# PSUM bank assignment and hand-over semaphores for the seven block products of the first FFN down projection

A Trainium2 kernel in raw Bass, reviewed for correctness before it was run.

## The reference

~~~python
import math
import jax, jax.numpy as jnp
from jax import lax
import numpy as np
D_MODEL = 1024
BATCH = 1
SEQ = 512
DEPTH = 1
CHUNK = 64
MIX_WIDTH = D_MODEL
LRU_WIDTH = MIX_WIDTH // 2
ATT_WIDTH = MIX_WIDTH - LRU_WIDTH
LRU_BLOCKS = 8
LRU_BLOCK_W = LRU_WIDTH // LRU_BLOCKS
CONV_W = 4
LRU_C = 8.0
ATT_HEADS = 8
ATT_HEAD_DIM = ATT_WIDTH // ATT_HEADS
Q_BLOCK = 128
D_FF = -(-8 * D_MODEL // (3 * 256)) * 256
IN_COLS = 2 * LRU_WIDTH + 3 * ATT_WIDTH
EPS = 1e-6
def rms_norm(x, g):
    xf = x.astype(jnp.float32)
    xf = xf * lax.rsqrt(jnp.mean(xf * xf, axis=-1, keepdims=True) + EPS)
    return xf.astype(x.dtype) * g
def causal_depthwise_conv(x, w, b):
    s = x.shape[1]
    xp = jnp.pad(x, ((0, 0), (CONV_W - 1, 0), (0, 0)))
    y = b
    for i in range(CONV_W):
        y = y + xp[:, i:i + s, :] * w[i]
    return y
def block_diag_linear(x, w, b):
    bsz, s, _ = x.shape
    xb = x.reshape(bsz, s, LRU_BLOCKS, LRU_BLOCK_W)
    y = jnp.einsum('bsnc,ncd->bsnd', xb, w) + b
    return y.reshape(bsz, s, LRU_WIDTH)
def rg_lru(x, w_rg, b_rg, w_ig, b_ig, lam):
    r = jax.nn.sigmoid(block_diag_linear(x, w_rg, b_rg).astype(jnp.float32))
    i = jax.nn.sigmoid(block_diag_linear(x, w_ig, b_ig).astype(jnp.float32))
    log_a = -LRU_C * r * jax.nn.softplus(-lam.astype(jnp.float32))
    a = jnp.exp(log_a)
    mult = jnp.sqrt(-jnp.expm1(2.0 * log_a))
    bterm = mult * (i * x.astype(jnp.float32))
    def combine(e1, e2):
        a1, b1 = e1
        a2, b2 = e2
        return a1 * a2, a2 * b1 + b2
    _, h = lax.associative_scan(combine, (a, bterm), axis=1)
    return h.astype(x.dtype)
def stick_breaking_attention(q, k, v):
    bsz, s, h, dh = q.shape
    nb = s // Q_BLOCK
    scale = 1.0 / math.sqrt(dh)
    qb = q.reshape(bsz, nb, Q_BLOCK, h, dh).transpose(1, 0, 2, 3, 4)
    key_pos = jnp.arange(s)
    def one_block(args):
        q_blk, blk = args
        z = jnp.einsum('bqhd,bkhd->bhqk', q_blk, k).astype(jnp.float32) * scale
        t = blk * Q_BLOCK + jnp.arange(Q_BLOCK)
        mask = key_pos[None, :] < t[:, None]
        log_beta = jax.nn.log_sigmoid(z)
        log_1mb = jnp.where(mask, jax.nn.log_sigmoid(-z), 0.0)
        suffix = lax.cumsum(log_1mb, axis=3, reverse=True) - log_1mb
        att = jnp.where(mask, jnp.exp(log_beta + suffix), 0.0)
        return jnp.einsum('bhqk,bkhd->bqhd', att.astype(v.dtype), v)
    out = lax.map(one_block, (qb, jnp.arange(nb)))
    return out.transpose(1, 0, 2, 3, 4).reshape(bsz, s, h, dh)
def first_inputs(seed: int = 0) -> dict:
    key = jax.random.key(seed)
    ks = jax.random.split(key, 20)
    f32 = jnp.float32
    nrm = lambda k, shp, sc: jax.random.normal(k, shp, f32) * sc
    gain = lambda k, shp: 1.0 + 0.05 * jax.random.normal(k, shp, f32)
    x = jax.random.normal(ks[0], (BATCH, SEQ, D_MODEL), f32)
    u = jax.random.uniform(ks[9], (DEPTH, LRU_WIDTH), f32, 0.9, 0.999)
    a0 = u ** (1.0 / LRU_C)
    lru_lambda = jnp.log(a0) - jnp.log1p(-a0)
    return {
        "x": x,
        "norm_mix": gain(ks[1], (DEPTH, D_MODEL)),
        "w_in": nrm(ks[2], (DEPTH, D_MODEL, IN_COLS), D_MODEL ** -0.5),
        "conv_w": nrm(ks[3], (DEPTH, CONV_W, LRU_WIDTH), CONV_W ** -0.5),
        "conv_b": nrm(ks[4], (DEPTH, LRU_WIDTH), 0.01),
        "w_rg": nrm(ks[5], (DEPTH, LRU_BLOCKS, LRU_BLOCK_W, LRU_BLOCK_W), LRU_BLOCK_W ** -0.5),
        "b_rg": nrm(ks[6], (DEPTH, LRU_BLOCKS, LRU_BLOCK_W), 0.01),
        "w_ig": nrm(ks[7], (DEPTH, LRU_BLOCKS, LRU_BLOCK_W, LRU_BLOCK_W), LRU_BLOCK_W ** -0.5),
        "b_ig": nrm(ks[8], (DEPTH, LRU_BLOCKS, LRU_BLOCK_W), 0.01),
        "lru_lambda": lru_lambda,
        "norm_lru_out": gain(ks[10], (DEPTH, LRU_WIDTH)),
        "norm_att_out": gain(ks[11], (DEPTH, ATT_WIDTH)),
        "w_out": nrm(ks[12], (DEPTH, MIX_WIDTH, D_MODEL), MIX_WIDTH ** -0.5),
        "norm_ffn": gain(ks[13], (DEPTH, D_MODEL)),
        "w_ffn_in": nrm(ks[14], (DEPTH, D_MODEL, 2 * D_FF), D_MODEL ** -0.5),
        "w_ffn_out": nrm(ks[15], (DEPTH, D_FF, D_MODEL), D_FF ** -0.5),
        "norm_final": gain(ks[16], (D_MODEL,)),
    }
def first_block(x, norm_mix, w_in, conv_w, conv_b, w_rg, b_rg, w_ig, b_ig, lru_lambda,
              norm_lru_out, norm_att_out, w_out, norm_ffn, w_ffn_in, w_ffn_out, norm_final):
    bsz, s, _ = x.shape
    for l in range(DEPTH):
        h = rms_norm(x, norm_mix[l])
        u = jnp.einsum('bsd,de->bse', h, w_in[l])
        o = 0
        lru_x = u[..., o:o + LRU_WIDTH]; o += LRU_WIDTH
        lru_g = u[..., o:o + LRU_WIDTH]; o += LRU_WIDTH
        q = u[..., o:o + ATT_WIDTH].reshape(bsz, s, ATT_HEADS, ATT_HEAD_DIM); o += ATT_WIDTH
        k = u[..., o:o + ATT_WIDTH].reshape(bsz, s, ATT_HEADS, ATT_HEAD_DIM); o += ATT_WIDTH
        v = u[..., o:o + ATT_WIDTH].reshape(bsz, s, ATT_HEADS, ATT_HEAD_DIM)
        xc = causal_depthwise_conv(lru_x, conv_w[l], conv_b[l])
        hl = rg_lru(xc, w_rg[l], b_rg[l], w_ig[l], b_ig[l], lru_lambda[l])
        y_lru = jax.nn.gelu(lru_g) * hl
        y_att = stick_breaking_attention(q, k, v).reshape(bsz, s, ATT_WIDTH)
        y = jnp.concatenate([rms_norm(y_lru, norm_lru_out[l]),
                             rms_norm(y_att, norm_att_out[l])], axis=-1)
        x = x + jnp.einsum('bse,ed->bsd', y, w_out[l])
        h2 = rms_norm(x, norm_ffn[l])
        gu = jnp.einsum('bsd,df->bsf', h2, w_ffn_in[l])
        x = x + jnp.einsum('bsf,fd->bsd', jax.nn.silu(gu[..., :D_FF]) * gu[..., D_FF:], w_ffn_out[l])
    return rms_norm(x, norm_final)
CONV_WIDTH = D_MODEL // 2
CONV_GROUPS = 8
CONV_K = 3
ATTN_HEADS = 8
HEAD_DIM = 64
ATTN_WIDTH = ATTN_HEADS * HEAD_DIM
N_BRANCH = 2
FFN_HIDDEN = 2816
FFN_CONV_K = 3
IN_SPLITS = (CONV_WIDTH, CONV_WIDTH, CONV_WIDTH, ATTN_WIDTH, ATTN_WIDTH, ATTN_WIDTH, ATTN_HEADS, N_BRANCH * D_MODEL)
IN_WIDTH = sum(IN_SPLITS)
def rms_norm_2(x, g):
    x32 = x.astype(jnp.float32)
    y = x32 * lax.rsqrt(jnp.mean(x32 * x32, axis=-1, keepdims=True) + EPS)
    return y.astype(x.dtype) * g
def causal_dwconv(x, w):
    K = w.shape[0]
    S = x.shape[1]
    xp = jnp.pad(x, ((0, 0), (K - 1, 0), (0, 0)))
    y = xp[:, K - 1:K - 1 + S, :] * w[K - 1]
    for k in range(K - 1):
        y = y + xp[:, k:k + S, :] * w[k]
    return y
def forgetting_attention(q, k, v, log_f):
    B, S, H, hd = q.shape
    scale = 1.0 / np.sqrt(hd).astype(np.float32)
    F = jnp.cumsum(log_f, axis=1).transpose(0, 2, 1)
    qh = q.transpose(0, 2, 1, 3).astype(jnp.float32) * scale
    kh = k.transpose(0, 2, 1, 3).astype(jnp.float32)
    vh = v.transpose(0, 2, 1, 3).astype(jnp.float32)
    nb = S // Q_BLOCK
    q_blocks = qh.reshape(B, H, nb, Q_BLOCK, hd).transpose(2, 0, 1, 3, 4)
    fq_blocks = F.reshape(B, H, nb, Q_BLOCK).transpose(2, 0, 1, 3)
    k_pos = jnp.arange(S)
    def one_block(args):
        q_blk, fq_blk, i = args
        q_pos = i * Q_BLOCK + jnp.arange(Q_BLOCK)
        s = jnp.einsum('bhqd,bhkd->bhqk', q_blk, kh) + fq_blk[..., None] - F[:, :, None, :]
        s = jnp.where(k_pos[None, :] <= q_pos[:, None], s, -jnp.inf)
        p = jax.nn.softmax(s, axis=-1)
        return jnp.einsum('bhqk,bhkd->bhqd', p, vh)
    o = lax.map(one_block, (q_blocks, fq_blocks, jnp.arange(nb)))
    o = o.transpose(1, 0, 3, 2, 4).reshape(B, S, H * hd)
    return o.astype(q.dtype)
def second_inputs(seed: int = 0) -> dict:
    key = jax.random.key(seed)
    ks = jax.random.split(key, 16)
    f32 = jnp.float32
    L = DEPTH
    x = jax.random.normal(ks[0], (BATCH, SEQ, D_MODEL), f32)
    norm_mix_g = 1.0 + 0.02 * jax.random.normal(ks[1], (L, D_MODEL), f32)
    w_in = jax.random.normal(ks[2], (L, D_MODEL, IN_WIDTH), f32) * D_MODEL ** -0.5
    b_f = 2.0 + 0.5 * jax.random.normal(ks[3], (L, ATTN_HEADS), f32)
    b_gate = 0.02 * jax.random.normal(ks[4], (L, N_BRANCH * D_MODEL), f32)
    conv_mix_w = jax.random.normal(ks[5], (L, CONV_K, CONV_WIDTH), f32) * CONV_K ** -0.5
    w_out_conv = jax.random.normal(ks[6], (L, CONV_WIDTH, D_MODEL), f32) * CONV_WIDTH ** -0.5
    w_out_attn = jax.random.normal(ks[7], (L, ATTN_WIDTH, D_MODEL), f32) * ATTN_WIDTH ** -0.5
    w_o = jax.random.normal(ks[8], (L, D_MODEL, D_MODEL), f32) * D_MODEL ** -0.5
    norm_ffn_g = 1.0 + 0.02 * jax.random.normal(ks[9], (L, D_MODEL), f32)
    w_up = jax.random.normal(ks[10], (L, D_MODEL, 2 * FFN_HIDDEN), f32) * D_MODEL ** -0.5
    conv_ffn_w = jax.random.normal(ks[11], (L, FFN_CONV_K, 2 * FFN_HIDDEN), f32) * FFN_CONV_K ** -0.5
    w_down = jax.random.normal(ks[12], (L, FFN_HIDDEN, D_MODEL), f32) * FFN_HIDDEN ** -0.5
    norm_f_g = 1.0 + 0.02 * jax.random.normal(ks[13], (D_MODEL,), f32)
    return {"x": x, "norm_mix_g": norm_mix_g, "w_in": w_in, "b_f": b_f, "b_gate": b_gate,
            "conv_mix_w": conv_mix_w, "w_out_conv": w_out_conv, "w_out_attn": w_out_attn,
            "w_o": w_o, "norm_ffn_g": norm_ffn_g, "w_up": w_up, "conv_ffn_w": conv_ffn_w,
            "w_down": w_down, "norm_f_g": norm_f_g}
def second_block(x, norm_mix_g, w_in, b_f, b_gate, conv_mix_w, w_out_conv, w_out_attn,
              w_o, norm_ffn_g, w_up, conv_ffn_w, w_down, norm_f_g):
    B, S, _ = x.shape
    split_idx = list(np.cumsum(IN_SPLITS)[:-1])
    for l in range(DEPTH):
        h = rms_norm_2(x, norm_mix_g[l])
        proj = h @ w_in[l]
        cb, cc, cin, q, k, v, f_logit, g_logit = jnp.split(proj, split_idx, axis=-1)
        u = causal_dwconv(cc * cin, conv_mix_w[l])
        y_conv = (cb * u) @ w_out_conv[l]
        log_f = jax.nn.log_sigmoid((f_logit + b_f[l]).astype(jnp.float32))
        o = forgetting_attention(q.reshape(B, S, ATTN_HEADS, HEAD_DIM),
                                 k.reshape(B, S, ATTN_HEADS, HEAD_DIM),
                                 v.reshape(B, S, ATTN_HEADS, HEAD_DIM), log_f)
        y_attn = o @ w_out_attn[l]
        gates = jax.nn.sigmoid(g_logit + b_gate[l])
        g_conv, g_attn = jnp.split(gates, 2, axis=-1)
        x = x + (g_conv * y_conv + g_attn * y_attn) @ w_o[l]
        h = rms_norm_2(x, norm_ffn_g[l])
        up = causal_dwconv(h @ w_up[l], conv_ffn_w[l])
        a, b = jnp.split(up, 2, axis=-1)
        x = x + (jax.nn.silu(a) * b) @ w_down[l]
    return rms_norm_2(x, norm_f_g)
def setup_inputs(seed=0):
    out = dict(first_inputs(seed))
    for name, value in second_inputs(seed + 1).items():
        if name != "x":
            out[name + "_2"] = value
    return out
def reference(
    x, norm_mix, w_in, conv_w, conv_b, w_rg, b_rg, w_ig, b_ig, lru_lambda, norm_lru_out,
    norm_att_out, w_out, norm_ffn, w_ffn_in, w_ffn_out, norm_final, norm_mix_g_2, w_in_2, b_f_2,
    b_gate_2, conv_mix_w_2, w_out_conv_2, w_out_attn_2, w_o_2, norm_ffn_g_2, w_up_2,
    conv_ffn_w_2, w_down_2, norm_f_g_2,
):
    x = first_block(
        x, norm_mix, w_in, conv_w, conv_b, w_rg, b_rg, w_ig, b_ig, lru_lambda, norm_lru_out,
        norm_att_out, w_out, norm_ffn, w_ffn_in, w_ffn_out, norm_final,
    )
    return second_block(
        x, norm_mix_g_2, w_in_2, b_f_2, b_gate_2, conv_mix_w_2, w_out_conv_2, w_out_attn_2,
        w_o_2, norm_ffn_g_2, w_up_2, conv_ffn_w_2, w_down_2, norm_f_g_2,
    )
_drawn_inputs = setup_inputs
def setup_inputs(seed=0):
    import zlib
    import numpy as np
    out = dict(_drawn_inputs(seed))
    spreads = {}
    factors = {'b_rg': 8.0,
     'b_ig': 8.0,
     'norm_mix_g_2': 2.859,
     'b_gate_2': 8.0,
     'norm_ffn_g_2': 12.461,
     'norm_f_g_2': 7.704}
    for name, (base, spread) in spreads.items():
        noise = np.random.default_rng([zlib.crc32(name.encode()), seed]).standard_normal(out[name].shape)
        drawn = base * np.exp(spread * noise) if base else spread * noise
        out[name] = __import__('jax').numpy.asarray(drawn.astype(out[name].dtype))
    for name, factor in factors.items():
        out[name] = (out[name] * factor).astype(out[name].dtype)
    return out
~~~

## The kernel before

This version failed with a data race:

~~~text
PsumBankConflict: PSUM bank conflict (core 0): DVE READ(psum) and the earlier PE WRITE(psum) both use PSUM bank 0, partitions 0-31, and nothing orders them: the earlier instruction is PE instruction #2022 and engine DVE is only synchronized with PE instructions through #2004. Two engines may not access one 2048-byte PSUM bank within the same 32-partition quadrant at the same time, reads included and whether or not their bytes overlap (here partitions 0-127 on PE and 0-127 on DVE): the bank is one single-ported RAM per partition and the hardware does not arbitrate. On trn2 the NEFF runs to completion and NRT reports TRAINIUM_NC_ERROR_TYPE_PSUM_COLLISION (NRT_EXEC_COMPLETED_WITH_ERR, code 1004), a colliding read can return corrupted data and a colliding Activation or DVE write is mostly dropped; measured for every pairing of a PE write, an Activation read or write and a DVE read or write in one block, clean across quadrants and across banks. Order the two with a semaphore wait, or put them on different banks. (neuron-cc's scheduler fences such pairs, in a pass concourse does not run; Tile serializes the accesses to each PSUM bank.)
Prior Instruction I-4251 :  PE Matmult out=[dt.float32@psum_set+256:[[4096, 128], [1, 256]]] in=[dt.float32r@part_hi_set+256:[[3072, 128], [1, 256]], dt.float32r@w_lo_set+640:[[4096, 128], [1, 128]]] start_tensor_calc=False stop_tensor_calc=True tile_size=(128, 128) tile_position=(0, 0) 
[cut]
~~~

Parts that the change does not touch are left out, as marked.

~~~python
from contextlib import ExitStack
import concourse.bass as bass
from concourse import mybir
F32 = mybir.dt.float32
F32R = mybir.dt.float32r
BF16 = mybir.dt.bfloat16
ALU = mybir.AluOpType
ACT = mybir.ActivationFunctionType
P = 128
TOKENS = 512
D = 1024
DC = D // P
TB = TOKENS // P
WIDTH = 512
WC = WIDTH // P
HEADS = 8
HD = WIDTH // HEADS
FF = 2816
FC = FF // P
EPS = 1e-6
SCALE = HD ** -0.5
MASKED = -1e30
SLAB = 2048
COLS_A = SLAB // DC
ROWS_B = SLAB // WIDTH
FFN_STEPS = FF // COLS_A
CAUSAL = sum(TOKENS - P * b for b in range(TB))
HALF = TOKENS // 2
KH = FC // 2
KEY_AT = [512, 128, 1024, 0]
QUERY_AT = [896, 1024, 512, 0]
QUERY_ORDER = [3, 2, 0, 1]
ROWS = [("norm_mix", 8), ("norm_ffn", 8), ("norm_final", 8), ("conv_w", 16), ("conv_b", 4), ("b_rg", 4),
        ("b_ig", 4), ("lru_lambda", 4), ("norm_lru_out", 4), ("norm_att_out", 4), ("norm_mix_g_2", 8),
        ("b_gate_2", 16), ("conv_mix_w_2", 12), ("norm_ffn_g_2", 8)]
AT = {}
_n = 0
FIRST_ROWS = ROWS[0][1]
# ... lines 39 to 41 left out
NROWS = _n
LRU_HEAD = 0
EARLY, EARLY_HEAD = 2, 3
TAP_ROWS = 3 * 2 * FC // 2
SLABS = []
HOME = []
def _add(w, kind, k0, nk, c0, nc_, home=None):
    SLABS.append((w, kind, k0, nk, c0, nc_))
    HOME.append(home or ("raw", sum(h[0] == "raw" for h in HOME), 0))
    return len(SLABS) - 1
def _cols_a(w, c0, n):
    first = len(SLABS)
    for j in range(n // COLS_A):
        _add(w, "A", 0, DC, c0 + j * COLS_A, COLS_A)
    return first
def _down(w):
    first = len(SLABS)
    for half in range(2):
        for k0 in range(0, FC, ROWS_B):
            _add(w, "B", k0, min(ROWS_B, FC - k0), half * WIDTH, WIDTH)
    return first
SUBS = [(0, 4), (4, 4), (8, 3)]
PRODUCTS = [("x", 0, (0, 0), (0, 0)),
            ("x", 1, (0, 1), (0, 1)),
            ("raw", 0, (1, 0), (1, 0)),
            ("x", 2, (1, 1), (0, 0)),
            ("y", 0, (1, 1), (1, 0)),
            ("y", 1, (0, 1), (0, 1)),
            ("x", 3, (1, 0), (1, 1))]
N_PARTS = len(PRODUCTS) * len(SUBS)
PRODUCT_BANK = [0, 2, 0, 4, 2, 6, 0]
MIX2_ORDER = [4, 5, 6, 7, 0, 1, 2, 3]
def _seven(w):
    first = len(SLABS)
    for place, stage, (kh, nh), _ in PRODUCTS:
        for j, (k0, nk) in enumerate(SUBS):
            _add(w, "B", kh * KH + k0, nk, nh * WIDTH, WIDTH, (place, j, stage) if place != "raw" else None)
    return first
S_LX = _cols_a("w_in", 0, WIDTH)
S_LG = _cols_a("w_in", WIDTH, WIDTH)
S_Q = _cols_a("w_in", 2 * WIDTH, WIDTH)
S_K = _cols_a("w_in", 3 * WIDTH, WIDTH)
S_V = _add("w_in", "B", 0, ROWS_B, 4 * WIDTH, WIDTH)
_add("w_in", "B", ROWS_B, ROWS_B, 4 * WIDTH, WIDTH)
S_OUT_LRU = _add("w_out", "B", 0, WC, 0, WIDTH)
_add("w_out", "B", 0, WC, WIDTH, WIDTH)
S_OUT_ATT = _add("w_out", "B", WC, WC, 0, WIDTH)
_add("w_out", "B", WC, WC, WIDTH, WIDTH)
S_FFN = len(SLABS)
for _i in range(FFN_STEPS):
    _add("w_ffn_in", "A", 0, DC, _i * COLS_A, COLS_A)
    _add("w_ffn_in", "A", 0, DC, FF + _i * COLS_A, COLS_A)
S_DOWN = _seven("w_ffn_out")
F_AT = 6 * WIDTH
S_K2 = _cols_a("w_in_2", 4 * WIDTH, WIDTH)
S_Q2 = _cols_a("w_in_2", 3 * WIDTH, WIDTH)
S_F2 = _add("w_in_2", "A", 0, DC, F_AT, P)
S_V2 = _add("w_in_2", "B", 0, ROWS_B, 5 * WIDTH, WIDTH)
_add("w_in_2", "B", ROWS_B, ROWS_B, 5 * WIDTH, WIDTH)
S_CC = _cols_a("w_in_2", WIDTH, WIDTH)
S_CIN = _cols_a("w_in_2", 2 * WIDTH, WIDTH)
S_CB = _cols_a("w_in_2", 0, WIDTH)
S_GC = _cols_a("w_in_2", F_AT + HEADS, D)
S_OC2 = _add("w_out_conv_2", "B", 0, WC, 0, WIDTH)
_add("w_out_conv_2", "B", 0, WC, WIDTH, WIDTH)
S_GA = _cols_a("w_in_2", F_AT + HEADS + D, D)
# ... lines 108 to 110 left out
S_UP = len(SLABS)
# ... lines 112 to 115 left out
N_SLABS = len(SLABS)
DOWN_SLABS = (N_SLABS - S_DOWN2) // 2
GROUP = []
# ... lines 119 to 138 left out
EVICTED_BEFORE = [sum(_shares_count(k) for k in range(g)) for g in range(GROUP[-1] + 1)]
def freed(g):
# ... lines 141 to 145 left out
    if S_DOWN <= s < S_K2:
        return "src_ready", src_count(C_MIX2 + (WC if s == S_DOWN else 2 * WC) - 1)
    if S_GC <= s < S_OC2:
        return "gate_pre", 2 * (s - S_GC + 1)
    if S_GA <= s < S_OA2:
        return "gate_pre", DC + 2 * (s - S_GA + 1)
    if S_O2 <= s < S_UP:
        return "src_ready", src_count(C_UP2 + 2 * (s - S_O2) + 1)
    if S_UP <= s < S_DOWN2:
        return "up_scaled", 2 * (s - S_UP + 1)
# ... lines 156 to 160 left out
SQ_FIRST = [0, 8, 12, 16, 24, 25, 40]
SQ_DONE = [8, 12, 16, 24, 39, 40, 48]
RSTD_AT = [0, 1, 2, 0, 1, 2, 0]
TURN = [0, 1, 2, 3, 5, 4, 6]
def two_blocks(nc, t, out):
    with ExitStack() as ctx:
        def sb(name, shape, dt=F32, where=None):
            return (where or ctx).enter_context(nc.sbuf_tensor(name, shape, dt))
        def sem(name):
            return ctx.enter_context(nc.semaphore(name))
        xT = sb("xT", [P, DC, TOKENS])
        raw = sb("raw", [P, 2, SLAB])
        w_hi = sb("w_hi", [P, 2, SLAB], F32R)
# ... lines 174 to 200 left out
        hid = sb("hid", [P, FC, TOKENS], F32, scope)
        part_hi = sb("part_hi", [P, 3, 4 * HALF], F32R, scope)
        part_lo = sb("part_lo", [P, 3, 4 * HALF], F32R, scope)
        x_buf = [sb("x_buf0", [P, SLAB], F32, scope), sb("x_buf1", [P, SLAB], F32, scope),
                 nc.alloc_sbuf_tensor_at("x_buf2", [P, 3 * WIDTH], F32, offset=act_base)]
# ... lines 206 to 267 left out
        psum = ctx.enter_context(nc.psum_tensor("psum", [P, 8, TOKENS], F32))
# ... lines 269 to 277 left out
        bd_zeroed = sem("bd_zeroed")
        const_bf = sem("const_bf")
        row_read = sem("row_read")
        par_done, par_ready = sem("par_done"), sem("par_ready")
        decay_ready = sem("decay_ready")
        lam_abs, lam_exp = sem("lam_abs"), sem("lam_exp")
        x_turned = sem("x_turned")
        w_hi_ready, w_lo_ready = sem("w_hi_ready"), sem("w_lo_ready")
        slab_done = sem("slab_done")
        evicted = sem("evicted")
        src_ready = sem("src_ready")
        act_hi_ready, act_lo_ready = sem("act_hi_ready"), sem("act_lo_ready")
        sq_ready, sq_summed = sem("sq_ready"), sem("sq_summed")
        ssq_done, root_done, rstd_ready = sem("ssq_done"), sem("root_done"), sem("rstd_ready")
        dve_step = sem("dve_step")
        act_step = sem("act_step")
        conv_done, gates_done, gate_read, tanh_done = sem("conv_done"), sem("gates_done"), sem("gate_read"), sem("tanh_done")
        root_t_done, gelu_done = sem("root_t_done"), sem("gelu_done")
        row_turned = sem("row_turned")
        lg_ready = sem("lg_ready")
        lru_scaled = sem("lru_scaled")
        v_half, v_read = sem("v_half"), sem("v_read")
        early_done, early_read = sem("early_done"), sem("early_read")
        z_done, z_abs, z_log, soft_ready = sem("z_done"), sem("z_abs"), sem("z_log"), sem("soft_ready")
        soft_hi_ready, soft_lo_ready = sem("soft_hi_ready"), sem("soft_lo_ready")
        suffix_done, att_ready, pv_done = sem("suffix_done"), sem("att_ready"), sem("pv_done")
        ffn_gate, ffn_silu = sem("ffn_gate"), sem("ffn_silu")
        ffn_up, ffn_hidden = sem("ffn_up"), sem("ffn_hidden")
        hid_hi_ready, hid_lo_ready = sem("hid_hi_ready"), sem("hid_lo_ready")
        sum_made, part_hi_ready, part_lo_ready = sem("sum_made"), sem("part_hi_ready"), sem("part_lo_ready")
        product_kept, corner_done, quarter_done = sem("product_kept"), sem("corner_done"), sem("quarter_done")
        xn_sq, xn_mean = sem("xn_sq"), sem("xn_mean")
        f_abs = sem("f_abs")
        ms2_ready, f_pre, f_exp, f_ln, f_sum = sem("ms2_ready"), sem("f_pre"), sem("f_exp"), sem("f_ln"), sem("f_sum")
        f_parts = sem("f_parts")
        negf_done, negf_ready = sem("negf_done"), sem("negf_ready")
        gate_pre, gate_ready = sem("gate_pre"), sem("gate_ready")
        s_done, s_max, p_exp, p_ready2, pt_done, pt_ready = sem("s_done"), sem("s_max"), sem("p_exp"), sem("p_ready2"), sem("pt_done"), sem("pt_ready")
        pv2_done = sem("pv2_done")
        up_scaled, up_tap, up_conv, up_silu = sem("up_scaled"), sem("up_tap"), sem("up_conv"), sem("up_silu")
        up_mid = sem("up_mid")
        up_hidden, up_hi, up_lo = sem("up_hidden"), sem("up_hi"), sem("up_lo")
        rows_done, xn_gained, xn_scaled = sem("rows_done"), sem("xn_gained"), sem("xn_scaled")
        xn_inverse = sem("xn_inverse")
        xn_turned, xn_ready, xn_sum, xn_root, xn_out, stored = sem("xn_turned"), sem("xn_ready"), sem("xn_sum"), sem("xn_root"), sem("xn_out"), sem("stored")
        def col(name, j, n=P):
            return par[0:n, AT[name] + j:AT[name] + j + 1]
        def tap_col(tap, chunk):
            return par[:, bass.ds(chunk + (NROWS + tap * 2 * FC), 1)]
        def home(s, n):
            place, at, _ = HOME[s]
            if place == "raw":
                return raw[:, at % 2, 0:n]
            return (x_buf if place == "x" else y_buf)[at][:, 0:n]
        def landed(s, step=0):
            place, at, stage = HOME[s]
            if place == "raw":
                return raw_in[at % 2], 16 * (at // 2 + 1 + step)
            if stage == 0:
                return (x_chain if place == "x" else y_chain)[at], 16
            return (x_added if place == "x" else y_added)[at], 16 * stage
        def quarter(n):
            kh, th = PRODUCTS[n // 3][3]
            k0, nk = SUBS[n % 3]
            return hid[:, kh * KH + k0:kh * KH + k0 + nk, th * HALF:(th + 1) * HALF]
        def part_view(x, n):
            nk = SUBS[n % 3][1]
            return x[:, n % 3, 0:nk * HALF].rearrange("p (k n) -> p k n", k=nk)
        block = ctx.enter_context(nc.Block())
        @block.sync
# ... lines 348 to 467 left out
        def _(act):
            A = nc.scalar.activation
# ... lines 470 to 485 left out
            def split_act(q, hi, src, gain, free=None):
                act.wait_ge(src_ready, src_count(q))
                if free is not None:
                    act.wait_ge(slab_done, free)
# ... lines 490 to 499 left out
            for c in range(DC):
                split_act(C_MIX + c, act_hi[:, c], xT[:, c], col("norm_mix", c))
                square(xT[:, c])
            split_w(1)
            root(N_MIX, psum[:, bank_of(0) + 3])
# ... lines 505 to 510 left out
            for s in range(0, S_V + 1):
# ... lines 512 to 518 left out
                if 2 <= s < 2 + WC:
# ... lines 520 to 522 left out
                    if c >= 2:
                        act.wait_ge(src_ready, C_LRU + c - 1)
                    A(gate_t[:, c % 2], psum[:, b + 2], ACT.Sigmoid, bias=col("b_rg", c)).then_inc(act_step, 1)
                    A(gate_i[:, c % 2], psum[:, b + 3], ACT.Sigmoid, bias=col("b_ig", c)).then_inc(gate_read, 1)
# ... lines 527 to 532 left out
                if 4 <= s < 4 + WC:
                    act.wait_ge(src_ready, C_LRU + s - 3)
                    square(lx[:, s - 4])
            nc.scalar.preload_act_table_set("natural_log_exp_and_others")
# ... lines 537 to 545 left out
            def att_operand(c):
                act.wait_ge(src_ready, C_ATT + c + 1)
                square(yatt[:, c])
                split_act(C_ATT + c, act_hi[:, WC + c], yatt[:, c], col("norm_att_out", c), S_V + 2)
# ... lines 550 to 595 left out
            def keep_product(bank, dst):
                A(dst.rearrange("p a n -> p (a n)"), psum[:, bank:bank + 2].rearrange("p a n -> p (a n)"),
                  ACT.Copy).then_inc(product_kept, 1)
            def mix2_operand(pos):
                c = MIX2_ORDER[pos]
# ... lines 601 to 733 left out
        def _(dve):
            V = nc.vector
# ... lines 736 to 747 left out
            def split_w(s, i=None):
# ... lines 749 to 753 left out
                V.tensor_tensor(w_lo[:, s % 2, 0:n], home(s, n), w_hi[:, s % 2, 0:n].bitcast(F32),
                                ALU.subtract).then_inc(w_lo_ready, 1)
            def split_act(q, hi, lo, src, gain=None):
                dve.wait_ge(act_hi_ready, q + 1)
# ... lines 758 to 774 left out
            for c in range(DC):
                dve.wait_ge(x_turned, c + 1)
                V.tensor_copy(xT[:, c], psum[:, c]).then_inc(src_ready, 1)
                if c == 0:
                    dve.wait_ge(par_ready, 1)
                else:
                    split_act(C_MIX + c - 1, act_hi[:, c - 1], act_lo[:, c - 1], xT[:, c - 1], col("norm_mix", c - 1))
            split_act(C_MIX + DC - 1, act_hi[:, DC - 1], act_lo[:, DC - 1], xT[:, DC - 1], col("norm_mix", DC - 1))
            split_w(1)
            def decay_rate():
# ... lines 785 to 816 left out
            def lru(c):
# ... lines 818 to 832 left out
                dve.wait_ge(gelu_done, c + 1)
                V.tensor_tensor(lx[:, c], lru_rc[:, :], lg[:, c], ALU.mult).then_inc(src_ready, 1)
                dve.wait_ge(src_ready, C_LRU + c + 1)
            inverse(N_MIX)
            for s in range(S_LX, S_V):
# ... lines 838 to 869 left out
            def log_part(h):
# ... lines 871 to 878 left out
                V.tensor_tensor(soft_lo[:, h % 2, P:], soft[:, h % 2, P:], soft_hi[:, h % 2, P:].bitcast(F32),
                                ALU.subtract).then_inc(soft_lo_ready, 1)
            def att_out(c):
                dve.wait_ge(pv_done, 2 * c + 2)
                V.tensor_copy(yatt[:, c], psum[:, 0]).then_inc(src_ready, 1)
            dve.wait_ge(v_half, 1)
            for b in (2, 3):
# ... lines 886 to 896 left out
            for h in range(HEADS):
# ... lines 898 to 900 left out
                if h > EARLY_HEAD and early_part(h - 1) and early_part(h - 1)[1]:
                    m = early_part(h - 1)[0]
                    dve.wait_ge(early_done, m + 1)
                    V.tensor_tensor(xT[:, m], psum[:, 1], xT[:, m], ALU.add).then_inc(early_read, 1)
                if 1 < h + 1 < HEADS:
                    log_part(h + 1)
# ... lines 907 to 915 left out
            for s in (S_OUT_LRU, S_OUT_LRU + 1):
                finished(s)
                for m in range(EARLY if s == S_OUT_LRU else 0, 4):
                    c = 4 * (s % 2) + m
                    ins = V.tensor_tensor(xT[:, c], bank(s, m), xT[:, c], ALU.add)
                    mark(ins) if m < 3 else free(ins)
                split_w(s + 2)
# ... lines 923 to 925 left out
            for s in (S_OUT_ATT, S_OUT_ATT + 1):
                finished(s)
                for m in range(4):
# ... lines 929 to 931 left out
                    settle()
                    V.tensor_tensor(xT[:, c], xT[:, c], tmp[:, m % 2], ALU.add).then_inc(src_ready, 1)
                    dve.wait_ge(src_ready, src_count(C_FFN + c))
                    if m:
                        split_act(C_FFN + c - 1, act_hi[:, c - 1], act_lo[:, c - 1], xT[:, c - 1], col("norm_ffn", c - 1))
                split_act(C_FFN + c, act_hi[:, c], act_lo[:, c], xT[:, c], col("norm_ffn", c))
                split_w(s + 2)
            inverse(N_FFN)
# ... lines 940 to 954 left out
            def split_part(n):
# ... lines 956 to 958 left out
                V.tensor_tensor(part_view(part_lo, n), quarter(n), part_view(part_hi, n).bitcast(F32),
                                ALU.subtract).then_inc(part_lo_ready, 1)
            with dve.Fori(0, FFN_STEPS - 1) as i:
                ffn_step(i, lambda: split_w(S_FFN + 2, i), lambda: split_w(S_FFN + 3, i))
            def last_gate():
                split_w(S_DOWN)
                for n in range(3):
                    split_part(n)
            ffn_step(FFN_STEPS - 1, last_gate, lambda: split_w(S_DOWN + 1))
            def block_of(kh, th, j):
                k0, nk = SUBS[j]
                return hid[:, kh * KH + k0:kh * KH + k0 + nk, th * HALF:(th + 1) * HALF]
            def make_sum(n):
                j = n % 3
                k0a, k0b, k1a, k1b = block_of(0, 0, j), block_of(0, 1, j), block_of(1, 0, j), block_of(1, 1, j)
                if n >= 3:
                    dve.wait_ge(sum_made, n - 2 if n < 9 else n - 5)
                dst, one, two = ((k0b, k0b, k1b), (k0a, k0a, k0b), (k1a, k1a, k0a), (k0b, k1b, k0a))[n // 3]
                V.tensor_tensor(dst, one, two, ALU.subtract).then_inc(sum_made, 1)
            def product(p):
                b = PRODUCT_BANK[p]
                return psum[:, b:b + 2].rearrange("p a (m n) -> p (a m) n", n=HALF)
            def kept(n):
                return tmp[:, n:n + 2].rearrange("p a (m n) -> p (a m) n", n=HALF)
            rest, p1, p5 = kept(4), kept(0), kept(2)
            xq = [[xT[:, nh * WC:(nh + 1) * WC, th * HALF:(th + 1) * HALF] for nh in range(2)] for th in range(2)]
            for n in range(N_PARTS - 1):
                if n < 12:
                    make_sum(n)
                finished(S_DOWN + n)
                split_w(S_DOWN + n + 2)
                split_part(n + 3)
                if n == 8:
                    V.tensor_tensor(xq[0][0], product(2), xq[0][0], ALU.add).then_inc(corner_done, 1)
                if n == 11:
                    dve.wait_ge(product_kept, 2)
                    mark(V.tensor_tensor(rest, product(3), p1, ALU.subtract))
                    mark(V.tensor_tensor(xq[1][1], xq[1][1], p5, ALU.add))
                    settle()
                    mark(V.tensor_tensor(xq[0][1], xq[0][1], rest, ALU.add))
                if n == 14:
                    settle()
                    mark(V.tensor_tensor(xq[0][1], product(4), xq[0][1], ALU.add))
                if n == 17:
                    mark(V.tensor_tensor(rest, product(5), rest, ALU.add))
                    settle()
                    mark(V.tensor_tensor(xq[1][0], xq[1][0], rest, ALU.subtract))
                    settle()
                    for m in range(WC):
                        V.tensor_tensor(xT[:, WC + m, HALF:], xT[:, WC + m, HALF:], rest[:, m], ALU.add).then_inc(src_ready, 1)
                if n in (18, 19):
                    for pos in range(2 * (n - 18), 2 * (n - 18) + 2):
                        c = MIX2_ORDER[pos]
                        dve.wait_ge(src_ready, src_count(C_MIX2 + pos))
                        split_act(C_MIX2 + pos, act_hi[:, c], act_lo[:, c], xT[:, c], gain_both[:, c:c + 1])
            for m in range(WC):
                pos = WC + m
                if m < 3:
                    dve.wait_ge(quarter_done, m + 1)
                else:
                    finished(S_K2 - 1)
                V.tensor_tensor(xT[:, m, HALF:], psum[:, m // 2, m % 2 * HALF:(m % 2 + 1) * HALF], xT[:, m, HALF:], ALU.add).then_inc(src_ready, 1)
                dve.wait_ge(src_ready, src_count(C_MIX2 + pos))
                if m:
                    split_act(C_MIX2 + pos - 1, act_hi[:, m - 1], act_lo[:, m - 1], xT[:, m - 1], gain_both[:, m - 1:m])
            split_act(C_MIX2 + DC - 1, act_hi[:, WC - 1], act_lo[:, WC - 1], xT[:, WC - 1], gain_both[:, WC - 1:WC])
            split_w(S_K2 + 1)
            dve.wait_ge(ssq_done, N_MIX2 + 1)
            mark(V.tensor_scalar(R(N_MIX2), bank(S_K2, 2), EPS, None, ALU.mult))
            settle()
            V.tensor_tensor(R(N_MIX2), bank(S_K2, 3), R(N_MIX2), ALU.add).then_inc(ms2_ready, 1)
            inverse(N_MIX2)
            both = R(N_MIX2)
            n_gate = 0
            for s in range(S_K2, S_OA2 - 1):
                finished(s)
                c0 = (s - S_K2) % 2 * 2 if s < S_V2 else (s - S_CC) % 2 * 2
                if s == S_F2:
                    free(V.tensor_tensor(fsum[:, 0], psum[0:HEADS, bank_of(GROUP[s])], rstd[0:HEADS, RSTD_AT[N_MIX2]], ALU.mult))
                    settle()
                    V.tensor_scalar(fsum[:, 0], fsum[:, 0], f_bias[:, 0:1], None, ALU.add).then_inc(f_pre, 1)
                elif s < S_V2:
                    for j in range(2):
                        if s < S_Q2:
                            ins = V.tensor_tensor(k2[:, c0 + j], bank(s, j), both, ALU.mult)
                        else:
                            ins = V.scalar_tensor_tensor(q2[:, c0 + j], bank(s, j), SCALE, both, ALU.mult, ALU.mult)
                    free(ins)
                elif s < S_CC:
                    if s > S_V2:
                        dve.wait_ge(row_turned, 2)
                        mark(V.tensor_copy(small[:, 52:52 + TB], psum[:, bank_of(GROUP[S_Q2]) + 3, 0:TB]))
# ... lines 1051 to 1075 left out
                if s == S_F2:
                    dve.wait_ge(f_ln, 1)
                    mark(V.scalar_tensor_tensor(fsum[:, 1], fsum[:, 0], 0.0, fsum[:, 1], ALU.min, ALU.subtract))
                    mark(V.memset(tmp[0:HEADS, 5], 1.0))
                    settle()
                    V.tensor_tensor_scan(fsum[:, 0], tmp[0:HEADS, 5], fsum[:, 1], 0.0, ALU.mult, ALU.subtract).then_inc(f_sum, 1)
                    dve.wait_ge(f_sum, 1)
                    V.tensor_copy(f_split[:, 0], fsum[:, 0]).then_inc(f_parts, 1)
                    dve.wait_ge(f_parts, 1)
                    V.tensor_tensor(f_split[:, 1], fsum[:, 0], f_split[:, 0].bitcast(F32), ALU.subtract).then_inc(f_parts, 1)
                if s == S_K2:
                    inverse(N_FINAL)
                if S_K2 <= s < S_K2 + 4:
                    for c in (2 * (s - S_K2), 2 * (s - S_K2) + 1):
                        dve.wait_ge(sq_ready, SQ_DONE[N_MIX2])
                        mark(V.scalar_tensor_tensor(xT[:, c], xT[:, c], col("norm_final", c), R(N_FINAL), ALU.mult, ALU.mult))
                if S_CIN <= s < S_CB:
                    settle()
# ... lines 1094 to 1107 left out
                if S_CB <= s < S_GC:
                    settle()
                    for j in range(2):
                        c = c0 + j
                        V.tensor_tensor(conv_u[:, c], conv_u[:, c], tmp[:, 4 + j], ALU.mult).then_inc(src_ready, 1)
                    dve.wait_ge(src_ready, src_count(C_Z2 + c0 + 1))
                if S_CB < s <= S_CB + 2:
                    for c in range(2 * (s - S_CB - 1), 2 * (s - S_CB)):
# ... lines 1116 to 1151 left out
            for s in range(S_OA2, S_O2):
# ... lines 1153 to 1155 left out
                for m in range(4):
# ... lines 1157 to 1159 left out
                    settle()
                    V.tensor_tensor(gc[:, c], gc[:, c], tmp[:, m], ALU.add).then_inc(src_ready, 1)
                    dve.wait_ge(src_ready, src_count(C_M2 + c))
                    if m:
                        split_act(C_M2 + c - 1, m_hi[:, c - 1], m_lo[:, c - 1], gc[:, c - 1])
                split_act(C_M2 + c, m_hi[:, c], m_lo[:, c], gc[:, c])
                split_w(s + 2)
            for s in range(S_O2, S_UP):
                finished(s)
                for j in range(2):
                    c = 2 * (s - S_O2) + j
                    V.tensor_tensor(xT[:, c], bank(s, j), xT[:, c], ALU.add).then_inc(src_ready, 1)
                split_w(s + 2)
                dve.wait_ge(src_ready, src_count(C_UP2 + c))
                for c in (c - 1, c):
                    split_act(C_UP2 + c, act_hi[:, c], act_lo[:, c], xT[:, c], col("norm_ffn_g_2", c))
            inverse(N_FFN2)
            with dve.Fori(0, FFN_STEPS) as i:
# ... lines 1178 to 1200 left out
                for j in range(2):
# ... lines 1202 to 1204 left out
                    V.tensor_tensor(hid_lo[:, at].rearrange("p a n -> p (a n)"), tmp[:, j],
                                    hid_hi[:, at].rearrange("p a n -> p (a n)").bitcast(F32),
                                    ALU.subtract).then_inc(hid_lo_ready, 1)
                dve.wait_ge(hid_lo_ready, 2 * i + 2)
            def add_rows(s, n):
# ... lines 1210 to 1248 left out
        def _(pe):
# ... lines 1250 to 1260 left out
            def wait_w(s, i=None):
                pe.wait_ge(w_lo_ready, s + 1 + (0 if i is None else 2 * i))
            def product(dst, stationary, moving, first, last):
                mm(dst, stationary[0], moving[0], start=first, stop=False)
                mm(dst, stationary[0], moving[1], start=False, stop=False)
# ... lines 1266 to 1271 left out
            def slab_a(s, q=None, i=None, part=act_part, order=range(DC)):
                wait_w(s, i)
                b = bank_of(GROUP[s])
                for pos, k in enumerate(order):
                    if q is not None:
                        pe.wait_ge(act_lo_ready, q + pos + 1)
                    for j in range(SLABS[s][5] // P):
                        ins = product(psum[:, b + j], w_part(s, k, j * P, P), part(k), pos == 0, pos == DC - 1)
                ins.then_inc(slab_done, 1)
            def slab_b(s, part, q=None, order=(0, 1, 2, 3), before_last=None):
# ... lines 1282 to 1286 left out
                for m in order:
                    if m == order[-1] and before_last is not None:
                        before_last()
                    for k in range(WC):
                        ins = product(psum[:, b + m], w_part(s, k, m * P, P), part(k), k == 0, k == WC - 1)
                ins.then_inc(slab_done, 1)
            def slab_v(s, part, before=lambda k: None):
# ... lines 1294 to 1297 left out
                for k in range(ROWS_B):
                    before(k)
                    for tb in range(TB):
                        ins = product(psum[:, b + tb], act_part(ROWS_B * part + k, tb * P, P), w_part(s, k, 0, WIDTH),
                                      part == 0 and k == 0, part == 1 and k == ROWS_B - 1)
                ins.then_inc(slab_done, 1)
# ... lines 1304 to 1324 left out
            for s in range(S_V):
                if s == 0:
                    pe.wait_ge(src_ready, 2)
                    pe.wait_ge(const_bf, 6)
                if s == S_Q:
# ... lines 1330 to 1391 left out
            def values_kq(h):
                pe.wait_ge(att_ready, 2 * h + 2)
                if h >= 2 and h % 2 == 0:
                    pe.wait_ge(src_ready, C_ATT + h // 2)
                values(h, att, v, 0).then_inc(pv_done, 1)
            pe.wait_ge(gate_read, WC)
# ... lines 1398 to 1404 left out
            for tb in (2, 3, 0, 1):
# ... lines 1406 to 1408 left out
                for k in range(ROWS_B):
                    ins = product(psum[:, bank_of(GROUP[S_V]) + tb], act_part(ROWS_B + k, tb * P, P), w_part(S_V + 1, k, 0, WIDTH),
                                  False, k == ROWS_B - 1)
                if tb == 3:
# ... lines 1413 to 1416 left out
            for h in range(1, HEADS):
# ... lines 1418 to 1424 left out
                if early_part(h):
# ... lines 1426 to 1431 left out
                    for k in (k0, k0 + 1):
                        ins = product(psum[:, 1], w_part(S_OUT_LRU, k, m * P, P), act_part(k), k == 0, k == WC - 1)
                    if k0:
                        ins.then_inc(early_done, 1)
            pe.wait_ge(att_ready, 2 * HEADS)
            values_kq(HEADS - 1)
            slab_b(S_OUT_LRU, act_part, q=C_LRU, order=range(EARLY, 4))
            pe.wait_ge(src_ready, C_ATT + WC)
            sum_squares(N_ATT, 0)
            pe.wait_ge(early_read, EARLY)
# ... lines 1442 to 1456 left out
            def down_rows(s_down, between):
                for s in range(s_down, s_down + 2 * DOWN_SLABS):
# ... lines 1459 to 1463 left out
                    for k in range(SLABS[s][3]):
# ... lines 1465 to 1467 left out
                        for m in range(4):
                            if s < N_SLABS - 1:
                                ins = product(psum[:, b + m], (hid_hi[:, n, m * P:(m + 1) * P], hid_lo[:, n, m * P:(m + 1) * P]),
                                              w_part(s, k, 0, WIDTH), n == 0, n == FC - 1)
                    if s == N_SLABS - 1:
                        for m in range(TB):
                            for k in range(SLABS[s][3]):
                                n = SLABS[s][2] + k
                                ins = product(psum[:, b + m], (hid_hi[:, n, m * P:(m + 1) * P], hid_lo[:, n, m * P:(m + 1) * P]),
                                              w_part(s, k, 0, WIDTH), False, n == FC - 1)
                            ins.then_inc(rows_done, 1)
                    else:
                        ins.then_inc(slab_done, 1)
                        between(s)
            up(S_FFN, C_FFN, N_FFN)
            def seven_product(n, k, m):
                at, slot = PRODUCT_BANK[n // 3], n % 3
                dst = psum[:, at + m // 2, m % 2 * HALF:(m % 2 + 1) * HALF]
                fresh = n % 3 == 0 and n // 3 not in (2, 4) and k == 0 and m % 2 == 0
                hi, lo = (x[:, slot, k * HALF:(k + 1) * HALF] for x in (part_hi, part_lo))
                wh, wl = w_part(S_DOWN + n, k, m * P, P)
                mm(dst, wh, hi, start=fresh, stop=False, skip_group_check=True)
                mm(dst, wh, lo, start=False, stop=False, skip_group_check=True)
                return mm(dst, wl, hi, start=False, stop=True, skip_group_check=True)
            pe.wait_ge(ffn_gate, 2 * FFN_STEPS)
            for n in range(N_PARTS):
                wait_w(S_DOWN + n)
                pe.wait_ge(part_lo_ready, n + 1)
                if n == 6:
                    pe.wait_ge(product_kept, 1)
                if n == 9:
                    pe.wait_ge(ffn_up, 2 * FFN_STEPS)
                if n == 12:
                    pe.wait_ge(product_kept, 2)
                if n == 18:
                    pe.wait_ge(corner_done, 1)
                nk = SUBS[n % 3][1]
                if n < N_PARTS - 1:
                    for k in range(nk):
                        for m in range(4):
                            ins = seven_product(n, k, m)
                else:
                    for m in range(4):
                        for k in range(nk):
                            ins = seven_product(n, k, m)
                        if m < 3:
                            ins.then_inc(quarter_done, 1)
                ins.then_inc(slab_done, 1)
            for s in list(range(S_K2, S_V2)) + list(range(S_CC, S_OA2 - 1)):
                if s == S_OC2:
                    pe.wait_ge(negf_ready, HEADS)
                if S_OC2 <= s < S_GA:
                    slab_b(s, lambda k: (z_hi[:, k], z_lo[:, k]), q=C_Z2)
                    continue
                wait_banks(GROUP[s])
                slab_a(s, **(dict(q=C_MIX2, order=MIX2_ORDER) if s == S_K2 else {}))
                if s == S_K2:
                    sum_squares(N_FINAL, bank_of(GROUP[s]) + 2)
                    sum_squares(N_MIX2, bank_of(GROUP[s]) + 3)
                if s == S_Q2:
                    pe.wait_ge(rstd_ready, TURN[N_MIX2] + 1)
                    turn_row(rstd[:, RSTD_AT[N_MIX2]], bank_of(GROUP[s]) + 3)
                if s == S_V2 - 1:
                    pe.wait_ge(row_turned, 2)
                    slab_v(S_V2, 0)
                    slab_v(S_V2 + 1, 1)
# ... lines 1534 to 1570 left out
            for j in range(2):
                for k in range(DC):
                    if j == 0 and k == WC:
                        wait_freed(GROUP[s - 1])
                        scores_qk(0)
                    ins = product(psum[:, bank_of(GROUP[s]) + j], w_part(s, k, j * P, P), act_part(k), k == 0, k == DC - 1)
            ins.then_inc(slab_done, 1)
            turn_probs(0)
            scores_qk(1)
            def branch_part(m):
# ... lines 1581 to 1583 left out
                for k in range(WC - 1):
                    product(psum[:, bank_of(GROUP[S_OA2]) + m], w_part(S_OA2, k, m * P, P), act_part(WC + k), k == 0, False)
            for h in range(1, HEADS):
                if h + 1 < HEADS:
# ... lines 1588 to 1600 left out
            for m in (1, 2, 3, 0):
                for k in range(WC - 1 if m else 0, WC):
                    ins = product(psum[:, bank_of(GROUP[S_OA2]) + m], w_part(S_OA2, k, m * P, P), act_part(WC + k), k == 0, k == WC - 1)
            ins.then_inc(slab_done, 1)
            slab_b(S_OA2 + 1, lambda k: act_part(WC + k))
# ... lines 1606 to 1608 left out
            def turn_x(s):
# ... lines 1610 to 1616 left out
                for tb in range(2):
                    for c in range(DC):
                        ins = nc.tensor.transpose(psum[:, 2 * tb + c // 4, (c % 4) * P:(c % 4 + 1) * P],
                                                  xT[:, c, (2 * k + tb) * P:(2 * k + tb + 1) * P], ident[:])
                ins.then_inc(xn_turned, 1)
            assert bank_of(GROUP[S_DOWN2]) == 4
            up(S_UP, C_UP2, N_FFN2)
            down_rows(S_DOWN2, turn_x)
NAMES = ["x", "norm_mix", "w_in", "conv_w", "conv_b", "w_rg", "b_rg", "w_ig", "b_ig", "lru_lambda", "norm_lru_out",
# ... lines 1626 to 1628 left out
def kernel(**inputs):
# ... lines 1630 to 1634 left out
    for name in NAMES:
        a = np.ascontiguousarray(inputs[name])
        arrays[f"in_{name}"] = a
        tensors[name] = nc.dram_tensor(f"in_{name}", a.shape, mybir.dt.from_np(a.dtype), kind="ExternalInput").ap()
    out = nc.dram_tensor("out", (1, TOKENS, D), F32, kind="ExternalOutput").ap()
# ... lines 1640 to 1643 left out
~~~

## The change

The first FFN's down projection is computed as seven half-size block products, each held in a pair of PSUM banks. The change moves the early products onto the banks freed by the gate half of the last FFN step, so that TensorE can start while VectorE is still evicting the up half. The product that later lands on the up half's banks waits for `ffn_up`. The last product reuses the fourth product's banks after `rest_begun`, which leaves banks 4-7 clear for the following projection.

~~~diff
--- before.py
+++ after.py
@@ -68,9 +68,9 @@
             ("y", 0, (1, 1), (1, 0)),
             ("y", 1, (0, 1), (0, 1)),
             ("x", 3, (1, 0), (1, 1))]
 N_PARTS = len(PRODUCTS) * len(SUBS)
-PRODUCT_BANK = [0, 2, 0, 4, 2, 6, 0]
+PRODUCT_BANK = [4, 6, 4, 0, 6, 2, 0]
 MIX2_ORDER = [4, 5, 6, 7, 0, 1, 2, 3]
 def _seven(w):
     first = len(SLABS)
     for place, stage, (kh, nh), _ in PRODUCTS:
@@ -304,9 +304,9 @@
         ffn_gate, ffn_silu = sem("ffn_gate"), sem("ffn_silu")
         ffn_up, ffn_hidden = sem("ffn_up"), sem("ffn_hidden")
         hid_hi_ready, hid_lo_ready = sem("hid_hi_ready"), sem("hid_lo_ready")
         sum_made, part_hi_ready, part_lo_ready = sem("sum_made"), sem("part_hi_ready"), sem("part_lo_ready")
-        product_kept, corner_done, quarter_done = sem("product_kept"), sem("corner_done"), sem("quarter_done")
+        product_kept, rest_begun, quarter_done = sem("product_kept"), sem("rest_begun"), sem("quarter_done")
         xn_sq, xn_mean = sem("xn_sq"), sem("xn_mean")
         f_abs = sem("f_abs")
         ms2_ready, f_pre, f_exp, f_ln, f_sum = sem("ms2_ready"), sem("f_pre"), sem("f_exp"), sem("f_ln"), sem("f_sum")
         f_parts = sem("f_parts")
@@ -988,12 +988,13 @@
                 finished(S_DOWN + n)
                 split_w(S_DOWN + n + 2)
                 split_part(n + 3)
                 if n == 8:
-                    V.tensor_tensor(xq[0][0], product(2), xq[0][0], ALU.add).then_inc(corner_done, 1)
+                    mark(V.tensor_tensor(xq[0][0], product(2), xq[0][0], ALU.add))
                 if n == 11:
                     dve.wait_ge(product_kept, 2)
-                    mark(V.tensor_tensor(rest, product(3), p1, ALU.subtract))
+                    V.tensor_tensor(rest, product(3), p1, ALU.subtract).then_inc(rest_begun, 1)
+                    dve.wait_ge(rest_begun, 1)
                     mark(V.tensor_tensor(xq[1][1], xq[1][1], p5, ALU.add))
                     settle()
                     mark(V.tensor_tensor(xq[0][1], xq[0][1], rest, ALU.add))
                 if n == 14:
@@ -1016,9 +1017,10 @@
                 if m < 3:
                     dve.wait_ge(quarter_done, m + 1)
                 else:
                     finished(S_K2 - 1)
-                V.tensor_tensor(xT[:, m, HALF:], psum[:, m // 2, m % 2 * HALF:(m % 2 + 1) * HALF], xT[:, m, HALF:], ALU.add).then_inc(src_ready, 1)
+                V.tensor_tensor(xT[:, m, HALF:], psum[:, PRODUCT_BANK[6] + m // 2, m % 2 * HALF:(m % 2 + 1) * HALF],
+                                xT[:, m, HALF:], ALU.add).then_inc(src_ready, 1)
                 dve.wait_ge(src_ready, src_count(C_MIX2 + pos))
                 if m:
                     split_act(C_MIX2 + pos - 1, act_hi[:, m - 1], act_lo[:, m - 1], xT[:, m - 1], gain_both[:, m - 1:m])
             split_act(C_MIX2 + DC - 1, act_hi[:, WC - 1], act_lo[:, WC - 1], xT[:, WC - 1], gain_both[:, WC - 1:WC])
@@ -1499,9 +1501,9 @@
                     pe.wait_ge(ffn_up, 2 * FFN_STEPS)
                 if n == 12:
                     pe.wait_ge(product_kept, 2)
                 if n == 18:
-                    pe.wait_ge(corner_done, 1)
+                    pe.wait_ge(rest_begun, 1)
                 nk = SUBS[n % 3][1]
                 if n < N_PARTS - 1:
                     for k in range(nk):
                         for m in range(4):
~~~

## The check

The check is the build for the chip, then a run in the instruction-level simulator with its race detector on. The run must end, and the outputs must be finite and agree with the reference within bounds. The ways it can end:

A. it passes
B. a data race: two accesses to the same memory (SBUF, PSUM or DRAM) that nothing orders, a PSUM bank conflict among them
C. a semaphore race: a wait that different increments can meet, or an increment or clear that is not ordered with a wait and can change what the wait sees
D. deadlock or hang: instructions wait on each other for ever, whether the build finds the cycle, the simulator stops, or the run times out
E. NaN or inf turns up in an output or on the way
F. wrong values: finite, but they differ from the reference by more than the check allows
G. a read of memory that was never written or still holds another tile's data, or an access out of bounds
H. the build refuses the kernel: no space, an operand or instruction that the hardware rules do not allow, or a check of the builder such as low-precision accumulation
I. the chip stops the program with an error

## The review, before the run

**Where the old conflict was.** The reported write is at `psum+256`, with `part_hi+256` and `w_lo+640`. That is slot 0, k=1, m=1, the 18th matmul of its slab, and DVE was synchronized exactly 18 PE instructions earlier. This fits n=0 writing bank 0 while DVE evicts the last up slab. Counting one group per slab, with each V pair as one group, puts `S_FFN` at group 13. The gate is then on banks 4-5 and up on 0-1.

**New banks `[4, 6, 4, 0, 6, 2, 0]`, product by product.**
- Product 0 uses 4-5, and `pe.wait_ge(ffn_gate, 2 * FFN_STEPS)` covers the gate eviction. Safe.
- Product 1 uses 6-7. Their earlier readers precede `ffn_gate`. Safe.
- Product 2 accumulates on 4-5 after `product_kept` 1. It shares a bank with product 0, as `fresh` requires.
- Product 3 uses 0-1 at n=9, after `ffn_up`. Safe.
- Product 4 accumulates on 6-7 after `product_kept` 2. It matches product 1.
- Product 5 starts fresh on 2-3, idle since the FFN began. Safe.
- Product 6 starts fresh on 0-1 after `pe.wait_ge(rest_begun, 1)`. The only reader of product 3 carries that increment. Safe.

**DVE reads beside the next PE slab.**
- n=8 reads 4-5 while PE writes 0-1.
- n=11 reads 0-1 while PE writes 6-7.
- n=14 reads 6-7 while PE writes 2-3.
- n=17 reads 2-3 while PE writes 0-1.

All four pairs are disjoint.

**Next projection.** The assertion that `S_DOWN2` is on bank 4, with 50 groups between, puts `S_K2` on bank 4. Its first write needs `act_lo_ready` from n=18, after DVE has read products 2 and 4. `S_K2 + 1` on bank 0 needs `split_w(S_K2 + 1)`, which follows every product 6 read.

**Zero regions.** `fresh` fires at m=0 and m=2 with k=0, once per bank. The odd quarter finds its bits clear and overwrites. Safe.

**Semaphores.** `rest_begun` gets one increment and has two waits at 1. DVE reaches it without needing PE past n=11, so there is no cycle. `mark` at n=8 replaces `corner_done`, whose only visible waiter is gone.

**Not visible.** The calls of `keep_product` are cut. A literal bank 0 or 2 there would copy the wrong product. The parameter suggests `PRODUCT_BANK` is passed.

**Least trusted place: the last slab, n=20.** PE runs m outermost and does `ins.then_inc(quarter_done, 1)` after each of the first three quarters. The destination is `psum[:, at + m // 2, m % 2 * HALF:...]` with `at` = 0:
- m=0 is bank 0, columns 0-255.
- m=1 is bank 0, columns 256-511.
- m=2 and m=3 share bank 1 in the same way.

After the increment for m=0, PE goes straight on to nine matmuls (nk=3, three each) into the other half of bank 0. No wait stands between them.

DVE does `dve.wait_ge(quarter_done, m + 1)` and then reads `psum[:, PRODUCT_BANK[6] + m // 2, ...]`. For m=0 that is bank 0 on all 128 partitions, ordered only after PE's m=0 matmuls. The m=1 writes are unordered with this read in both directions.

The m=2 read against the m=3 writes in bank 1 has the same shape. The m=1 read is safe, because PE has moved to bank 1. The m=3 read is safe through `finished(S_K2 - 1)`.

The Trainium skill's PSUM page says two engines on one bank and 32-partition quadrant collide even at disjoint columns. The earlier tool message says the same: "whether or not their bytes overlap". The bank swap leaves this pair where it was, since product 6 was already on bank 0; the n=0 conflict simply came first. DVE may arrive late in practice, but the detector judges by ordering, and `quarter_done >= 1` does not cover m=1.

A repair would signal once per bank, after m=1 and at the end, or put each quarter in its own bank.

Chances: A 6%, B 84%, C 1%, D 2%, E 1%, F 4%, G 1%, H 1%, I 0%.

Forecast: B

## The result

The version failed with a data race.

~~~text
RaceCondition: Single-core race (core 0)
WRITE(tmp) without proper synchronization with prior op READ(tmp) which is DVE instruction #342, but this WRITE is only synchronized with DVE instructions through #341.
Prior Instruction I-2095 : DVE TensorTensor out=[dt.float32@xT_set+2816:[[4096, 128], [1, 256]]] in=[dt.float32@xT_set+2816:[[4096, 128], [1, 256]], dt.float32@tmp_set+2304:[[3072, 128], [1, 256]]] op=AluOpType.add  update:S[src_ready]++1
Current Instruction I-925 : ACT Activation wait:S[sq_summed]>=23 out=[dt.float32@tmp_set+2048:[[3072, 128], [1, 512]]] in=[dt.float32@xT_set+2048:[[4096, 128], [1, 512]], 0, 1, 0] func=ActivationFunctionType.Square  update:S[sq_ready]++1
~~~

## The repair

A later version passed the same check. Against the failing version:

~~~diff
--- before.py
+++ after.py
@@ -299,19 +299,19 @@
         v_half, v_read = sem("v_half"), sem("v_read")
         early_done, early_read = sem("early_done"), sem("early_read")
         z_done, z_abs, z_log, soft_ready = sem("z_done"), sem("z_abs"), sem("z_log"), sem("soft_ready")
         soft_hi_ready, soft_lo_ready = sem("soft_hi_ready"), sem("soft_lo_ready")
         suffix_done, att_ready, pv_done = sem("suffix_done"), sem("att_ready"), sem("pv_done")
         ffn_gate, ffn_silu = sem("ffn_gate"), sem("ffn_silu")
         ffn_up, ffn_hidden = sem("ffn_up"), sem("ffn_hidden")
         hid_hi_ready, hid_lo_ready = sem("hid_hi_ready"), sem("hid_lo_ready")
         sum_made, part_hi_ready, part_lo_ready = sem("sum_made"), sem("part_hi_ready"), sem("part_lo_ready")
-        product_kept, rest_begun, quarter_done = sem("product_kept"), sem("rest_begun"), sem("quarter_done")
+        product_kept, rest_begun, half_done = sem("product_kept"), sem("rest_begun"), sem("half_done")
         xn_sq, xn_mean = sem("xn_sq"), sem("xn_mean")
         f_abs = sem("f_abs")
         ms2_ready, f_pre, f_exp, f_ln, f_sum = sem("ms2_ready"), sem("f_pre"), sem("f_exp"), sem("f_ln"), sem("f_sum")
         f_parts = sem("f_parts")
         negf_done, negf_ready = sem("negf_done"), sem("negf_ready")
         gate_pre, gate_ready = sem("gate_pre"), sem("gate_ready")
         s_done, s_max, p_exp, p_ready2, pt_done, pt_ready = sem("s_done"), sem("s_max"), sem("p_exp"), sem("p_ready2"), sem("pt_done"), sem("pt_ready")
         pv2_done = sem("pv2_done")
         up_scaled, up_tap, up_conv, up_silu = sem("up_scaled"), sem("up_tap"), sem("up_conv"), sem("up_silu")
@@ -592,18 +592,20 @@
                 made = {1: 0, 3: 3, 4: 6, 5: 9}.get(n // 3)
                 if made is not None:
                     act.wait_ge(sum_made, made + n % 3 + 1)
                 A(part_view(part_hi, n), quarter(n), ACT.Copy).then_inc(part_hi_ready, 1)
             def keep_product(bank, dst):
                 A(dst.rearrange("p a n -> p (a n)"), psum[:, bank:bank + 2].rearrange("p a n -> p (a n)"),
                   ACT.Copy).then_inc(product_kept, 1)
             def mix2_operand(pos):
                 c = MIX2_ORDER[pos]
+                if pos == 0:
+                    act.wait_ge(src_ready, src_count(C_MIX2 + WC - 1))
                 split_act(C_MIX2 + pos, act_hi[:, c], xT[:, c], gain_both[:, c:c + 1])
                 square(xT[:, c])
                 square(xT[:, c], col("norm_final", c))
             with act.Fori(0, FFN_STEPS - 1) as i:
                 split_w(S_FFN + 2, i)
                 silus(i)
                 split_w(S_FFN + 3, i)
                 act.wait_ge(ffn_hidden, 2 * i + 2)
             split_w(S_DOWN)
@@ -1008,21 +1010,21 @@
                     for m in range(WC):
                         V.tensor_tensor(xT[:, WC + m, HALF:], xT[:, WC + m, HALF:], rest[:, m], ALU.add).then_inc(src_ready, 1)
                 if n in (18, 19):
                     for pos in range(2 * (n - 18), 2 * (n - 18) + 2):
                         c = MIX2_ORDER[pos]
                         dve.wait_ge(src_ready, src_count(C_MIX2 + pos))
                         split_act(C_MIX2 + pos, act_hi[:, c], act_lo[:, c], xT[:, c], gain_both[:, c:c + 1])
             for m in range(WC):
                 pos = WC + m
-                if m < 3:
-                    dve.wait_ge(quarter_done, m + 1)
-                else:
+                if m == 0:
+                    dve.wait_ge(half_done, 1)
+                if m == 2:
                     finished(S_K2 - 1)
                 V.tensor_tensor(xT[:, m, HALF:], psum[:, PRODUCT_BANK[6] + m // 2, m % 2 * HALF:(m % 2 + 1) * HALF],
                                 xT[:, m, HALF:], ALU.add).then_inc(src_ready, 1)
                 dve.wait_ge(src_ready, src_count(C_MIX2 + pos))
                 if m:
                     split_act(C_MIX2 + pos - 1, act_hi[:, m - 1], act_lo[:, m - 1], xT[:, m - 1], gain_both[:, m - 1:m])
             split_act(C_MIX2 + DC - 1, act_hi[:, WC - 1], act_lo[:, WC - 1], xT[:, WC - 1], gain_both[:, WC - 1:WC])
             split_w(S_K2 + 1)
             dve.wait_ge(ssq_done, N_MIX2 + 1)
@@ -1506,20 +1508,20 @@
                 nk = SUBS[n % 3][1]
                 if n < N_PARTS - 1:
                     for k in range(nk):
                         for m in range(4):
                             ins = seven_product(n, k, m)
                 else:
                     for m in range(4):
                         for k in range(nk):
                             ins = seven_product(n, k, m)
-                        if m < 3:
-                            ins.then_inc(quarter_done, 1)
+                        if m == 1:
+                            ins.then_inc(half_done, 1)
                 ins.then_inc(slab_done, 1)
             for s in list(range(S_K2, S_V2)) + list(range(S_CC, S_OA2 - 1)):
                 if s == S_OC2:
                     pe.wait_ge(negf_ready, HEADS)
                 if S_OC2 <= s < S_GA:
                     slab_b(s, lambda k: (z_hi[:, k], z_lo[:, k]), q=C_Z2)
                     continue
                 wait_banks(GROUP[s])
                 slab_a(s, **(dict(q=C_MIX2, order=MIX2_ORDER) if s == S_K2 else {}))
~~~

## Which parts matter

Each of these was run through the same check:

- only the part of the repair at lines 601 to 601 (from `split_act(C_MIX2 + pos, act_hi[:, c], xT[:, c], gain_both[:, c:c + 1])`) of the failing version: failed with a data race ("PsumBankConflict: PSUM bank conflict (core 0): DVE READ(psum) and the earlier PE WRITE(psum) both use PSUM bank 0, partitions 0-31, and nothing orders them: the earlier instruction is PE instruction #2910 and engine DVE is only synchronized with PE instructions through #2901. Two engines may not access one 2048-byte PSUM bank within the same 32-partition quadrant at the same time, reads included and whether or not their bytes overlap (here partitions 0-127 on PE and 0-127 on DVE): the bank is one single-ported RAM per partition and the hardware does not ")
- the repair without its part at lines 601 to 601 (from `split_act(C_MIX2 + pos, act_hi[:, c], xT[:, c], gain_both[:, c:c + 1])`) of the failing version: failed with a data race, as before

## Why

**The fault.** The message is about an SBUF scratch buffer, not a PSUM bank. With 512 columns per slot, the addresses decode as follows:
- `xT_set+2816` is 5·512 + 256, which is `xT[:, 5, HALF:]`.
- `tmp_set+2304` is 4·512 + 256, the second half of `tmp[:, 4]`.
- The ACT write `tmp_set+2048` with 512 columns is all of `tmp[:, 4]`, and its input `xT_set+2048` is `xT[:, 4]`.

On DVE, `rest` is `kept(4)`, which is `tmp[:, 4:6]` cut into four pieces of 256 columns. At n == 17 the loop `for m in range(WC)` runs `V.tensor_tensor(xT[:, WC + m, HALF:], xT[:, WC + m, HALF:], rest[:, m], ALU.add).then_inc(src_ready, 1)`. Trip m=1 writes `xT[:, 5, HALF:]` and reads `rest[:, 1]`. That is DVE #342, so the add before it, #341, is m=0.

On ACT, `mix2_operand(0)` takes c = `MIX2_ORDER[0]` = 4. `split_act` waits with `act.wait_ge(src_ready, src_count(q))` for q = C_MIX2 + 0, which the m=0 add satisfies. The `square(xT[:, c])` that follows shows `sq_summed>=23` as its wait in the message, GpSimd's progress through earlier squares, and writes the whole slot.

One quarter's increment thus releases a write over two quarters of `rest`. Nothing orders the m=1 read of the same slot before that write, hence "only synchronized with DVE instructions through #341". The second square of `mix2_operand(0)` would threaten `rest[:, 2]` and `rest[:, 3]` in the same way if squares alternate between slots 4 and 5. The rotation fits `sq_summed>=23`, but the body of `square` is not printed and no run reports that pair.

The diff under review touches none of these lines. The earlier version stopped at a PSUM conflict before it could report this one.

**The repair.** The part at line 601 adds, for pos 0, `act.wait_ge(src_ready, src_count(C_MIX2 + WC - 1))`. ACT now starts its first operand after all four adds, so every read of `rest` is done before either square writes `tmp`. This is a cure, since it orders the actual reader before the actual writer. It cannot deadlock, because DVE issues the four adds with no wait between them. The repair without this part failed with a data race as before.

That part alone is not enough. With it alone, the check failed on PSUM bank 0, with PE at #2910 and DVE synchronized through #2901. The gap of nine is one quarter of slab n=20: nk=3 times three matmuls. DVE's m=0 read waited for `quarter_done` 1, which covers the m=0 matmuls, while PE's m=1 matmuls write the other half of the same bank.

The remaining lines cure this second fault. `half_done` is incremented after m == 1, when both quarters of bank 0 are finished. DVE waits for it once before m=0, then does `finished(S_K2 - 1)` before m=2, the first read of bank 1. The semaphore rename at line 308, the PE increment and the DVE waits belong together.

Both parts are therefore needed, each for its own fault.

**Not settled.** The runs do not show which of the two faults would be more likely to spoil values on hardware.

## On a chip

The `tmp` race can do harm: the engines run independently, as the Trainium skill's architecture overview says, and if ACT's square reached `tmp[:, 4]` before DVE's m=1 add had read it, `xT[:, 5, HALF:]` would get wrong values without an error. How often is not shown, since ACT first runs its split while DVE goes straight to m=1. The second fault is a PSUM collision where the two accesses overlap in time, which the tool text puts at code 1004 with possibly corrupted reads.

## The review in hindsight

The letter was right and the place named was a real fault: the run with only the line-601 part fails there, nine PE instructions apart, exactly the "nine matmuls (nk=3, three each)" the review counted. It was not the fault that stopped this version, and the review does not mention the one that did.

The statement "n=17 reads 2-3 while PE writes 0-1", closed with "All four pairs are disjoint.", is right about the banks, but the review looks at n=17 as a PSUM question only. The n == 17 code also reads `rest`, an alias of `tmp[:, 4:6]`, and releases ACT once per quarter through `src_ready`. The review traced neither who else writes `tmp` nor what ACT may start after the first increment.

The visible code showed half of this: `rest` as `kept(4)`, the increment on each m, and ACT's `act.wait_ge(src_ready, src_count(q))`. The destination of `square` and most of `mix2_operand` are left out, so the clash could not be proved. It could have stood beside `keep_product` under "Not visible", as a question about the other users of `tmp`.

## What to carry to other kernels

When a loop signals once per piece, compare the piece with what the waiter then touches: here one quarter's increment released a write over a slot holding two quarters, and another released a read of a bank that PE was still writing. Check the scratch operands of the signalling instruction, and of the pieces still to come after it, as well as the outputs, because the consumer's wait may cover the output and not the buffer it is about to reuse. The race reports of the earlier version and of this one each named one fault while another was still in the code, so after a bank fix, re-examine unchanged hand-overs further on.
